# A change to a kernel

A Trainium2 kernel in raw Bass for eight cores. Each change is traced through the code before it is run; then its result is given, and at the end why.

## The inputs

From the reference program:

~~~python
D_MODEL = 1024
BATCH = 16
SEQ = 2048
DEPTH = 1
CONV_WIDTH = D_MODEL
CONV_KERNEL = 31
GLA_HEADS = 4
GLA_KEY_DIM = D_MODEL // 2
GLA_VAL_DIM = D_MODEL
GLA_DK = GLA_KEY_DIM // GLA_HEADS
GLA_DV = GLA_VAL_DIM // GLA_HEADS
GATE_RANK = 16
GATE_TEMP = 16.0
CHUNK = 64
EPS = 1e-6
IN_SIZES = (CONV_WIDTH, CONV_WIDTH, CONV_WIDTH,
            GLA_KEY_DIM, GLA_KEY_DIM, GLA_VAL_DIM, GATE_RANK, GLA_VAL_DIM,
            D_MODEL, D_MODEL)
IN_SPLITS = tuple(int(s) for s in np.cumsum(IN_SIZES)[:-1])
IN_WIDTH = int(sum(IN_SIZES))
kernel_name = "hybrid_conformer_conv_gla_gated_merge"
def setup_inputs(seed: int = 0) -> dict:
    key = jax.random.key(seed)
    ks = jax.random.split(key, 16)
    f32 = jnp.float32
    nrm = lambda k, shape, scale: jax.random.normal(k, shape, f32) * scale
    L = DEPTH
    return {
        "x": jax.random.normal(ks[0], (BATCH, SEQ, D_MODEL), f32),
        "norm_g": 1.0 + nrm(ks[1], (L, D_MODEL), 0.02),
        "w_in": nrm(ks[2], (L, D_MODEL, IN_WIDTH), D_MODEL ** -0.5),
        "conv_w": nrm(ks[3], (L, CONV_KERNEL, CONV_WIDTH), CONV_KERNEL ** -0.5),
        "conv_b": nrm(ks[4], (L, CONV_WIDTH), 0.02),
        "conv_ln_g": 1.0 + nrm(ks[5], (L, CONV_WIDTH), 0.02),
        "conv_ln_b": nrm(ks[6], (L, CONV_WIDTH), 0.02),
        "w_conv_out": nrm(ks[7], (L, CONV_WIDTH, D_MODEL), CONV_WIDTH ** -0.5),
        "gate_w2": nrm(ks[8], (L, GATE_RANK, GLA_KEY_DIM), GATE_RANK ** -0.5),
        "gate_b": nrm(ks[9], (L, GLA_KEY_DIM), 0.1),
        "gla_norm_g": 1.0 + nrm(ks[10], (L, GLA_DV), 0.02),
        "w_gla_out": nrm(ks[11], (L, GLA_VAL_DIM, D_MODEL), GLA_VAL_DIM ** -0.5),
        "w_out": nrm(ks[12], (L, D_MODEL, D_MODEL), D_MODEL ** -0.5),
        "final_g": 1.0 + nrm(ks[13], (D_MODEL,), 0.02),
    }
~~~

## The kernel

This version passes the check below. Parts that the changes do not touch are left out, as marked.

~~~python
import numpy as np
from contextlib import ExitStack
import concourse.bass as bass
import concourse.mybir as mybir
from concourse.bass_utils import run_bass_kernel_spmd
F32 = mybir.dt.float32
BF16 = mybir.dt.bfloat16
AF = mybir.ActivationFunctionType
ALU = mybir.AluOpType
D = 1024
SEQ = 2048
NCORE = 8
# ... lines 13 to 17 left out
KTAPS = 31
U_CG = lambda c: 2 * c
U_CV = lambda c: 2 * c + 1
# ... lines 21 to 28 left out
U_WCO = lambda c: 64 + G_ORDER.index(("co", c))
U_MG = lambda c: 64 + G_ORDER.index(("mg", c))
U_WGO = lambda c: 64 + G_ORDER.index(("go", c))
U_WO = lambda half: 88 + 4 * half
# ... lines 33 to 46 left out
class Weights:
    def __init__(self, n_tiles):
# ... lines 49 to 54 left out
        self.stage, self.stage_use, self.engine, self.cast = {}, {}, {}, {}
# ... lines 56 to 59 left out
        for g in range(n):
            sl = self.slot[g]
            self.prev[g] = last.get(sl)
            self.stores_before[g] = stored.get(sl)
# ... lines 64 to 71 left out
            elif not self.built[g]:
                way = (sl, self.fresh[g])
                landed[way] = landed.get(way, 0) + 1
# ... lines 75 to 79 left out
class Queue:
# ... lines 81 to 83 left out
    def wait_ge(self, sem, value):
        if value > self.passed.get(sem.name, 0):
            self.e.wait_ge(sem, value)
            self.passed[sem.name] = value
def nth(t, per, i):
    return t * per + i + 1
# ... lines 90 to 93 left out
def conv_bank(c):
    return (1, 2, 3, 0)[c % 4]
# ... lines 96 to 103 left out
def build_nc(n_tiles=NT):
# ... lines 105 to 107 left out
    pp_d = nc.dram_tensor("pp", [128, 56], F32, kind="ExternalInput").ap()
# ... lines 109 to 113 left out
    with ExitStack() as es:
        def sb(name, shape, dt):
            return es.enter_context(nc.sbuf_tensor("sb_" + name, shape, dt))
        def ps(name, shape, dt):
            return es.enter_context(nc.psum_tensor("ps_" + name, shape, dt))
        def sem(name):
            return es.enter_context(nc.semaphore(name))
        wglr = sb("wglr", [128, 256], BF16)
        identb = sb("identb", [128, 128], BF16)
        maskb = sb("maskb", [128, 128], BF16)
        onesb = sb("onesb", [128, 128], BF16)
        scanm = sb("scanm", [128, 512], BF16)
        Gn = sb("Gn", [128, D], F32)
        Gf = sb("Gf", [128, D], F32)
        pp = sb("pp", [128, 56], F32)
        gw2 = sb("gw2", [128, 512], BF16)
        glr = sb("glr", [128, 512], BF16)
        wn = sb("wn", [128, NB, 1024], BF16)
        wf = sb("wf", [128, NS, 1024], F32)
# ... lines 133 to 141 stand in the diff
        atm = big[:, 10752:11776].rearrange("p (c t) -> p c t", c=2)
        kts = big[:, 11776:13824].rearrange("p (h s t) -> p h s t", h=4, s=4)
        U1 = sb("U1", [128, 8, T], F32)
        sgr = sb("sgr", [128, 4, D], BF16)
        vT = sb("vT", [128, 4, D], BF16)
        yb = sb("yb", [128, 8, T], BF16)
        qs = sb("qs", [128, 4, T], BF16)
        ks = sb("ks", [128, 4, T], BF16)
        Tst = sb("Tst", [128, 4, 256], F32)
        Rbf = sb("Rbf", [128, 2, 4, 256], BF16)
        ssx = sb("ssx", [128, 16], F32)
        sso = sb("sso", [128, 4, 4], F32)
        tail = sb("tail", [128, 4], F32)
        gar = sb("gar", [128, 4, 4], F32)
        FP = sb("FP", [128, 10, 512], F32)
        HL = sb("HL", [128, 2, 512], BF16)
        sel = sb("sel", [128, 2, 128], BF16)
        junk = sb("junk", [128, 256], BF16)
        pb = [ps("pb%d" % i, [128, 512], F32) for i in range(6)]
        pb6 = ps("pb6", [128, 1024], BF16)
        pb = pb + [pb6, ps("pb7", [128, 512], F32)]
        y4 = yb[:].rearrange("p (s a) t -> p s (a t)", s=4)
        HP = sgr[:].rearrange("p s (a t) -> p (s a) t", a=2)
        fsq = qs[:].rearrange("p (k a) t -> p k (a t)", k=2)
# ... lines 166 to 173 stand in the diff
        def halves(ap):
            return ap.rearrange("p (q n) -> p q n", q=2)
        W = Weights(n_tiles)
        def by_half(ap, k):
            return ap.rearrange("p (h k m) -> p h k m", h=4, k=2)[:, :, k, :]
        def slot(g):
            return wn[:, W.slot[g], :]
        MU, RS = 8, 9
        x4 = FP[:, 0:4, :].rearrange("p a t -> p (a t)")
        f4 = FP[:, 4:8, :].rearrange("p a t -> p (a t)")
# ... lines 184 to 193 left out
        p_xt, p_gi, p_gz, p_cg, p_cv, p_v = [sem("p_" + n) for n in ("xt", "gi", "gz", "cg", "cv", "v")]
        p_cm, p_st, p_fs, p_qk, p_gr = [sem("p_" + n) for n in ("cm", "st", "fs", "qk", "gr")]
        p_sc, p_kt, p_o, p_kv, p_ot = [sem("p_" + n) for n in ("sc", "kt", "o", "kv", "ot")]
        p_cz, p_mc, p_wco, p_mg, p_wgo, p_wo = [sem("p_" + n) for n in ("cz", "mc", "wco", "mg", "wgo", "wo")]
        a_sqx, a_xt, a_gi, a_gz, a_ln, a_th = [sem("a_" + n) for n in ("sqx", "xt", "gi", "gz", "ln", "th")]
        a_ex, a_v, a_cu, a_cs, a_rs, a_si = [sem("a_" + n) for n in ("ex", "v", "cu", "cs", "rs", "si")]
        a_gr, a_kt, a_sqo, a_ot, a_cz, a_mc = [sem("a_" + n) for n in ("gr", "kt", "sqo", "ot", "cz", "mc")]
        a_mg, a_sqf, a_wc, a_hi = [sem("a_" + n) for n in ("mg", "sqf", "wc", "hi")]
# ... lines 202 to 208 stand in the diff
        c_id, c_cst, c_pp, c_gn, c_gf = [sem("c_" + n) for n in ("id", "cst", "pp", "gn", "gf")]
        s_wn = [sem("wn%d" % i) for i in range(NB)]
        s_wq = [sem("wq%d" % i) for i in range(NB)]
        s_wf = [sem("wf%d" % i) for i in range(NS)]
        s_ws = [sem("ws%d" % i) for i in range(NSTORE)]
        s_x0 = [sem("x0%d" % i) for i in range(2)]
# ... lines 215 to 221 stand in the diff
                return (p_cv if uid % 2 else p_cg), nth(t, 8, uid // 2)
            if uid < 20:
                return p_v, nth(t, 8, 3)
            if uid < 28:
                return p_cm, nth(t, 8, uid - 20)
# ... lines 227 to 236 left out
            if uid < 88:
                for c in range(8):
                    for of, done in ((U_WCO, p_wco), (U_MG, p_mg), (U_WGO, p_wgo)):
                        if of(c) == uid:
                            return done, nth(t, 8, c)
            return p_wo, nth(t, 8, 4 * ((uid - 88) // 4) + 3)
        def wait_h(q, t):
            q.wait_ge(a_xt, nth(t, 4, 3))
# ... lines 245 to 247 left out
            return s_ws[k % NSTORE], 16 * (k // NSTORE + 1)
        def cast_done(g):
            return (a_wc if W.engine[g] == "A" else d_wc), W.cast[g]
        def tensor_program(e):
            q = Queue(e)
            bank_free = {}
            turn = Turn()
            next_bank = turn.next
            def open_bank(b, sem, value):
                if b in bank_free:
                    q.wait_ge(*bank_free[b])
                bank_free[b] = (sem, value)
            def weights(t, uid):
                g = t * N_U + uid
                if g in W.stage:
                    q.wait_ge(*cast_done(g))
                elif W.built[g]:
                    q.wait_ge(d_bc, uid - U_CONV(0) + 1)
                else:
                    q.wait_ge((s_wq if W.fresh[g] else s_wn)[W.slot[g]], 16 * W.land[g])
                return slot(g)
            def project(t, uid, src, done, b):
                wap = weights(t, uid)
                for kc in range(8):
                    i = e.matmul(pb[b][:], lhsT=wap[:, kc * 128:(kc + 1) * 128], rhs=src[:, kc, :],
                                 start=(kc == 0), stop=(kc == 7))
                i.then_inc(done, 1)
# ... lines 275 to 280 stand in the diff
                q.wait_ge(d_hb, j + 1)
                open_bank(6, a_xt, j + 1)
                for c in range(8):
                    i = e.transpose(out=pb6[:, c * 128:(c + 1) * 128], in_=hb[:, s % 2, c * 128:(c + 1) * 128],
                                    identity=identb[:])
                i.then_inc(p_xt, 1)
            def gate_in(t):
# ... lines 288 to 290 left out
                open_bank(b, a_gi, t + 1)
                for kc in range(8):
                    p = kc % 4
                    i = e.matmul(pb[b][32 * p:32 * p + 32, :], lhsT=wglr[:, kc * 32:kc * 32 + 32],
                                 rhs=hT[:, t % 2, kc, :], start=(kc < 4), stop=(kc >= 4), tile_position=(0, 32 * p))
                i.then_inc(p_gi, 1)
            def gate_z(t):
                q.wait_ge(g_cst, 6)
                q.wait_ge(a_gi, t + 1)
                for h in range(4):
                    b = next_bank()
                    open_bank(b, a_gz, nth(t, 4, h))
                    e.matmul(pb[b][:], lhsT=gw2[:, h * 128:(h + 1) * 128], rhs=glr[:],
                             start=True, stop=True).then_inc(p_gz, 1)
# ... lines 305 to 314 stand in the diff
                    i = e.matmul(pb[b][:], lhsT=hT[:, t % 2, kc, s * 128:(s + 1) * 128],
                                 rhs=wap[:, (kc % 2) * 512:(kc % 2) * 512 + 512], start=(kc == 0), stop=(kc == 7))
                i.then_inc(done, 1)
            def values(t, half):
                for s in range(4):
# ... lines 320 to 322 left out
                    if half == 0 or s % 2 == 0:
                        open_bank(b, d_v, nth(t, 6, s if half == 0 else 4 + s // 2))
                    else:
                        open_bank(b, a_v, nth(t, 2, s // 2))
                    wide(t, U_V(half), s, p_v, b)
# ... lines 328 to 341 stand in the diff
                q.wait_ge(g_cst, 4)
                if p == 0:
                    open_bank(4, d_lo, t + 1)
                q.wait_ge(d_cc, nth(t, 8, 2 * p + 1))
                q.wait_ge(a_cs, nth(t, 8, 2 * p + 1))
                for k in range(4):
                    i = e.matmul(pb[4][32 * k:32 * k + 32, :], lhsT=onesb[:, 0:32], rhs=HP[:, 4 * (p % 2) + k, :],
                                 start=(p == 0), stop=(p == 3), tile_position=(0, 32 * k))
                i.then_inc(p_st, 1)
            def conv_means(t):
                q.wait_ge(g_sel, 5)
                for k, b, at in ((0, 5, 0), (1, 7, 2)):
                    open_bank(b, d_rs, nth(t, 3, at))
                    q.wait_ge(d_lo, t + 1)
                    i = e.matmul(pb[b][:], lhsT=sel[:, k, :], rhs=HL[:, 1, :], start=True, stop=True)
                i.then_inc(p_fs, 1)
            def scores(t, s):
                cs = slice(s * 128, (s + 1) * 128)
                q.wait_ge(d_qk, nth(t, 8, 7))
                open_bank(4, d_at, nth(t, 4, s))
                for h in range(4):
                    i = e.matmul(pb[4][:, h * 128:(h + 1) * 128], lhsT=ks[:, h, cs], rhs=qs[:, h, cs],
                                 start=True, stop=True)
                i.then_inc(p_sc, 1)
                open_bank(6, a_kt, nth(t, 4, s))
# ... lines 367 to 369 left out
            def attend(t, s):
# ... lines 371 to 375 left out
                open_bank(0, d_on, nth(t, 4, s))
                open_bank(1, d_on, nth(t, 4, s))
                for h in range(4):
                    o = pb[h // 2][:, (h % 2) * 256:(h % 2) * 256 + 256]
# ... lines 380 to 385 left out
                open_bank(2, d_T, nth(t, 16, 4 * s + 1))
                open_bank(3, d_T, nth(t, 16, 4 * s + 3))
                for h in range(4):
                    e.matmul(pb[2 + h // 2][:, (h % 2) * 256:(h % 2) * 256 + 256],
                             lhsT=kts[:, h, s, :], rhs=vT[:, s, h * 256:(h + 1) * 256],
                             start=True, stop=True).then_inc(p_kv, 1)
            def o_transposes(t, s):
                q.wait_ge(d_on, nth(t, 4, s))
                open_bank(6, a_ot, nth(t, 4, s))
# ... lines 395 to 398 left out
            def filler(t, i):
                b = next_bank()
                if i < 8:
                    open_bank(b, a_cz, nth(t, 8, i))
                    project_h(t, U_CZ(i), p_cz, b)
                else:
                    open_bank(b, a_mc, nth(t, 8, i - 8))
                    project_h(t, U_MC(i - 8), p_mc, b)
            def conv_out(t, c):
                b = next_bank()
                open_bank(b, d_wco, nth(t, 8, c))
                wap = weights(t, U_WCO(c))
                for kc in range(8):
                    q.wait_ge(d_cz, nth(t, 8, kc))
                    i = e.matmul(pb[b][:], lhsT=wap[:, kc * 128:(kc + 1) * 128], rhs=aconv[:, kc, :],
                                 start=(kc == 0), stop=(kc == 7))
                i.then_inc(p_wco, 1)
            def merge_gate(t, c):
                b = next_bank()
                open_bank(b, a_mg, nth(t, 8, c))
                project_h(t, U_MG(c), p_mg, b)
            def gla_out(t, c):
                b = next_bank()
                wait_agla(q, t)
                open_bank(b, d_wgo, nth(t, 8, c))
                project(t, U_WGO(c), agla, p_wgo, b)
            def out_part(t, half, s, b, k0, k1):
                for kc in range(k0, k1):
                    wap = weights(t, U_WO(half) + kc // 2)
                    q.wait_ge(g_yb, nth(t, 8, kc))
                    i = e.matmul(pb[b][:], lhsT=yb[:, kc, s * 128:(s + 1) * 128],
                                 rhs=wap[:, (kc % 2) * 512:(kc % 2) * 512 + 512], start=(kc == 0), stop=(kc == 7))
                if k1 == 8:
                    i.then_inc(p_wo, 1)
            def out_all(t, half, s):
                b = next_bank()
                open_bank(b, d_add, nth(t, 8, 4 * half + s))
# ... lines 436 to 438 left out
            for t in range(n_tiles):
# ... lines 440 to 450 left out
                for h in range(8):
                    b = conv_bank(h)
                    open_bank(b, d_qk, nth(t, 8, h))
                    project_h(t, U_Q(h) if h < 4 else U_K(h - 4), p_qk, b)
# ... lines 455 to 458 left out
                for i in range(8):
                    b = conv_bank(i)
                    if i == 7:
                        scores(t, 0)
                    open_bank(b, a_gr, nth(t, 8, i))
# ... lines 464 to 492 left out
                for s in range(2):
                    open_bank(b01[s], d_add, nth(t, 8, s))
# ... lines 495 to 503 left out
        def scalar_program(e):
# ... lines 505 to 508 left out
            def casts(t, uid):
                while turn_cast["next"] < len(W.staged) and W.staged[turn_cast["next"]] <= t * N_U + uid + LEAD:
# ... lines 511 to 519 left out
                    q.wait_ge(c_pp, 16)
                    for k in range(2):
                        i = e.activation(out=by_half(slot(g), k), in_=by_half(wf[:, W.stage[g], :], k), func=AF.Copy,
                                         scale=pp[:, 24 + k:25 + k])
# ... lines 524 to 532 left out
            def x_evict(t, s):
                q.wait_ge(p_xt, nth(t, 4, s))
                e.activation(out=hT[:, t % 2, :, s * 128:(s + 1) * 128],
                             in_=pb6[:].rearrange("p (c t) -> p c t", c=8), func=AF.Copy).then_inc(a_xt, 1)
            def gate_in(t):
                b = next_bank()
                q.wait_ge(p_gi, t + 1)
                e.activation(out=glr[:], in_=pb[b][:], func=AF.Copy).then_inc(a_gi, 1)
            def gate_z(t):
                q.wait_ge(c_pp, 16)
# ... lines 543 to 545 left out
                for h in range(4):
                    b = next_bank()
                    q.wait_ge(p_gz, nth(t, 4, h))
                    e.activation(out=FP[:, 4 + h, :], in_=pb[b][:], func=AF.Exp, scale=-1.0,
                                 bias=pp[:, 32 + h:33 + h]).then_inc(a_gz, 1)
                q.wait_ge(a_gz, nth(t, 4, 3))
                e.activation(out=f4, in_=f4, func=AF.Ln, bias=1.0).then_inc(a_ln, 1)
# ... lines 553 to 560 left out
            def filler(t, i):
                b = next_bank()
                if i < 8:
                    q.wait_ge(p_cz, nth(t, 8, i))
                    e.activation(out=halves(aconv[:, i, :]), in_=phases(pb[b][:]), func=AF.Silu).then_inc(a_cz, 1)
                else:
                    q.wait_ge(p_mc, nth(t, 8, i - 8))
                    e.activation(out=yb[:, i - 8, :], in_=pb[b][:], func=AF.Tanh, scale=0.5).then_inc(a_mc, 1)
            def o_evict(t, s):
                q.wait_ge(p_ot, nth(t, 4, s))
                e.activation(out=agla[:, :, s * 128:(s + 1) * 128], in_=pb6[:].rearrange("p (c t) -> p c t", c=8),
                             func=AF.Copy).then_inc(a_ot, 1)
            def conv_evict(t, c):
                b = conv_bank(c)
                q.wait_ge(p_cm, nth(t, 8, c))
                if c >= 4:
                    q.wait_ge(s_rm[c // 2 - 2], 32 * (t + 1))
                for r in range(2):
                    i = e.activation(out=stg[:, c // 2 % 2, r, c % 2, :], in_=pb[b][:, 256 * r:256 * r + 256],
                                     func=AF.Identity, scale=0.5, bias=pp[:, 40 + 2 * c + r:41 + 2 * c + r])
                i.then_inc(a_cu, 1)
            def conv_square(t, c):
                q.wait_ge(s_rm[c // 2], 32 * (t + 1))
                if c >= 4:
                    q.wait_ge(p_st, nth(t, 4, c // 2 - 2))
                elif t > 0:
                    q.wait_ge(d_on, nth(t - 1, 4, 3))
                else:
                    q.wait_ge(d_bc, 8)
                    q.wait_ge(g_cst, 7)
                e.activation(out=HP[:, 4 * (c // 2 % 2) + 2 * (c % 2) + 1, :], in_=U1[:, c, :],
                             func=AF.Square).then_inc(a_cs, 1)
            def v_evict(t, s):
                q.wait_ge(p_v, nth(t, 8, 4 + s))
                e.activation(out=vT[:, s, 512:1024], in_=pb[value_bank(4 + s)][:], func=AF.Copy).then_inc(a_v, 1)
            def ln_silu(t, c):
                casts(t, U_Q(0) + c + (3 if c >= 4 else 0))
                q.wait_ge(d_lm, nth(t, 8, c))
                e.activation(out=U1[:, c, :], in_=U1[:, c, :], func=AF.Silu, scale=pp[:, 8 + c:9 + c],
                             bias=pp[:, 16 + c:17 + c]).then_inc(a_si, 1)
            def gate_r(t, i):
# ... lines 602 to 604 left out
                e.activation(out=sgr[:, i % 4, i // 4 * 512:i // 4 * 512 + 512], in_=pb[conv_bank(i)][:],
# ... lines 606 to 610 left out
            def o_squares(t, s):
                for h in range(4):
                    q.wait_ge(p_o, nth(t, 16, 4 * s + h // 2 * 2 + 1))
                    q.wait_ge(a_sqo, 16 * t + 4 * s + h)
                    e.activation(out=junk[:], in_=pb[h // 2][:, (h % 2) * 256:(h % 2) * 256 + 256],
# ... lines 616 to 621 left out
            for t in range(n_tiles):
                more = t + 1 < n_tiles
                for c in range(8):
                    casts(t, U_CG(c))
                    b = next_bank()
                    next_bank()
                    q.wait_ge(p_cg, nth(t, 8, c))
                    if c >= 2:
                        q.wait_ge(d_u, nth(t, 8, c - 2))
# ... lines 631 to 635 left out
                    e.activation(out=FP[:, 8 + c % 2, :], in_=pb[b][:], func=AF.Tanh, scale=0.5).then_inc(a_th, 1)
# ... lines 637 to 641 left out
                q.wait_ge(d_sub, nth(t, 4, 3))
                q.wait_ge(d_gar, nth(t, 3, 2))
                e.activation(out=f4, in_=x4, func=AF.Exp, scale=1.0 / 16.0)
                e.activation(out=x4, in_=x4, func=AF.Exp, scale=-1.0 / 16.0).then_inc(a_ex, 1)
                e.activation(out=gar[:], in_=gar[:], func=AF.Exp, scale=-1.0 / 16.0).then_inc(a_ex, 1)
                for s in range(4):
# ... lines 648 to 654 stand in the diff
                casts(t, U_V(1) + 1)
                conv_square(t, 2)
                conv_square(t, 3)
                v_evict(t, 1)
                casts(t, U_V(1) + 2)
                conv_square(t, 4)
# ... lines 661 to 666 left out
                e.activation(out=HL[:, 0, :], in_=pb[4][:], func=AF.Copy, scale=pp[:, 36:37]).then_inc(a_hi, 1)
                q.wait_ge(d_rs, nth(t, 3, 2))
                e.activation(out=FP[:, RS, :], in_=FP[:, RS, :], func=AF.Ln, bias=pp[:, 30:31]).then_inc(a_rs, 1)
                q.wait_ge(a_rs, nth(t, 2, 0))
                e.activation(out=FP[:, RS, :], in_=FP[:, RS, :], func=AF.Exp, scale=-0.5).then_inc(a_rs, 1)
# ... lines 672 to 697 left out
                for c in range(8):
# ... lines 699 to 706 left out
                    e.activation(out=FP[:, c % 4, :], in_=pb[b][:], func=AF.Tanh, scale=0.5).then_inc(a_mg, 1)
# ... lines 708 to 731 left out
        def vector_program(e):
# ... lines 733 to 735 left out
            def constants():
                q.wait_ge(c_id, 16)
                e.tensor_copy(out=identb[:], in_=FP[:, 8, 0:128]).then_inc(d_cst, 1)
                q.wait_ge(c_pp, 16)
                e.tensor_scalar(out=pp[:, 32:36], in0=pp[:, 32:36], scalar1=-1.0, scalar2=0.0,
                                op0=ALU.mult, op1=ALU.add).then_inc(d_cst, 1)
            turn_cast = {"next": 0}
            def casts(t, uid):
                while turn_cast["next"] < len(W.staged) and W.staged[turn_cast["next"]] <= t * N_U + uid + LEAD:
# ... lines 745 to 753 left out
                    q.wait_ge(c_pp, 16)
                    for k in range(2):
                        i = e.tensor_scalar(out=by_half(slot(g), k), in0=by_half(wf[:, W.stage[g], :], k),
                                            scalar1=pp[:, 24 + k:25 + k], scalar2=1.0, op0=ALU.mult, op1=ALU.mult)
                    i.then_inc(d_wc, 1)
            def conv_weights(c):
# ... lines 760 to 764 left out
                e.tensor_tensor(out=slot(g).rearrange("p (k m q) -> p k m q", k=32, q=2),
                                in0=taps[:, c, :, :].unsqueeze(2).to_broadcast([128, 32, 16, 2]),
                                in1=delta.unsqueeze(1).unsqueeze(3).to_broadcast([128, 32, 16, 2]),
                                op=ALU.mult).then_inc(d_bc, 1)
            def x_norm(t, s):
# ... lines 770 to 774 left out
                e.scalar_tensor_tensor(out=hb[:, s % 2, :], in0=xin(t, s), scalar=ssx[:, col:col + 1],
                                       in1=Gn[:], op0=ALU.mult, op1=ALU.mult).then_inc(d_hb, 1)
            def glu(t, c):
                next_bank()
                b = next_bank()
                j = 8 * t + c
                q.wait_ge(a_th, j + 1)
                q.wait_ge(p_cv, j + 1)
# ... lines 783 to 791 stand in the diff
                e.tensor_tensor_scan(out=FP[:, 4 + h, :], data0=scanm[:], data1=FP[:, 4 + h, :], initial=0.0,
                                     op0=ALU.mult, op1=ALU.add).then_inc(d_sc, 1)
            def decay_sub(t, h):
                a = slice(4 * h, 4 * h + 4)
                q.wait_ge(d_sc, nth(t, 4, h))
# ... lines 797 to 800 left out
            def chunk_decays(t):
# ... lines 802 to 807 left out
                e.tensor_tensor(out=gar[:, :, 1:4], in0=ref[:, :, 1:4], in1=tl[:, :, 0:3],
                                op=ALU.add).then_inc(d_gar, 1)
                q.wait_ge(g_ms, 2 * (t // TPS + 1))
                e.tensor_tensor(out=gar[:, :, 0:1], in0=ref[:, :, 0:1], in1=tail[:].unsqueeze(2),
                                op=ALU.add).then_inc(d_gar, 1)
                q.wait_ge(d_gar, nth(t, 3, 1))
                e.tensor_copy(out=tail[:].unsqueeze(2), in_=tl[:, :, 3:4]).then_inc(d_gar, 1)
            def v_evict(t, half, s):
# ... lines 816 to 821 stand in the diff
                    q.wait_ge(p_st, nth(t, 4, c // 2 - 2))
                elif t > 0:
                    q.wait_ge(a_gr, nth(t - 1, 8, 7))
                else:
                    q.wait_ge(g_cst, 7)
                e.tensor_copy(out=HP[:, 4 * (c // 2 % 2) + 2 * (c % 2), :], in_=U1[:, c, :]).then_inc(d_cc, 1)
            def sums_rest(t):
# ... lines 829 to 831 left out
                e.tensor_tensor(out=HL[:, 1, :], in0=pb[4][:], in1=HL[:, 0, :], op=ALU.subtract).then_inc(d_lo, 1)
            def conv_stats(t):
                q.wait_ge(p_fs, t + 1)
                e.tensor_copy(out=FP[:, MU, :], in_=pb[5][:]).then_inc(d_rs, 1)
                q.wait_ge(d_rs, nth(t, 3, 0))
                e.tensor_tensor(out=FP[:, RS, :], in0=FP[:, MU, :], in1=FP[:, MU, :], op=ALU.mult).then_inc(d_rs, 1)
                q.wait_ge(d_rs, nth(t, 3, 1))
                e.tensor_tensor(out=FP[:, RS, :], in0=pb[7][:], in1=FP[:, RS, :], op=ALU.subtract).then_inc(d_rs, 1)
            def ln_scale(t, c):
                q.wait_ge(g_ln, nth(t, 8, c))
                q.wait_ge(a_rs, nth(t, 2, 1))
                e.tensor_tensor(out=U1[:, c, :], in0=U1[:, c, :], in1=FP[:, RS, :], op=ALU.mult).then_inc(d_lm, 1)
            def qk(t, h):
                b = conv_bank(h)
# ... lines 846 to 849 left out
                if h < 4:
                    e.scalar_tensor_tensor(out=qs[:, h, :], in0=pb[b][:], scalar=float(128 ** -0.5), in1=FP[:, h, :],
                                           op0=ALU.mult, op1=ALU.mult).then_inc(d_qk, 1)
                else:
                    e.tensor_tensor(out=ks[:, h - 4, :], in0=pb[b][:], in1=FP[:, h, :],
                                    op=ALU.mult).then_inc(d_qk, 1)
            def conv_gate(t, i):
                q.wait_ge(a_si, nth(t, 8, i))
                q.wait_ge(a_cz, nth(t, 8, i))
                e.tensor_tensor(out=aconv[:, i, :], in0=U1[:, i, :], in1=aconv[:, i, :],
                                op=ALU.mult).then_inc(d_cz, 1)
            def mask(t, s):
# ... lines 862 to 865 left out
                e.tensor_tensor(out=atm[:, s % 2, :].rearrange("p (h t) -> p h t", h=4),
                                in0=pb[4][:].rearrange("p (h t) -> p h t", h=4),
                                in1=maskb[:].unsqueeze(1).to_broadcast([128, 4, 128]),
                                op=ALU.mult).then_inc(d_at, 1)
            def state(t, s):
                q.wait_ge(a_ex, nth(t, 2, 1))
                for h in range(4):
# ... lines 873 to 876 left out
                    e.scalar_tensor_tensor(out=Tst[:, h, :], in0=Tst[:, h, :], scalar=gar[:, h, s:s + 1],
                                           in1=pb[2 + h // 2][:, (h % 2) * 256:(h % 2) * 256 + 256],
                                           op0=ALU.mult, op1=ALU.add).then_inc(d_T, 1)
            def o_norm(t, s):
# ... lines 881 to 884 left out
                for h in range(4):
                    i = e.scalar_tensor_tensor(out=on[:, s % 2, h * 256:(h + 1) * 256],
                                               in0=pb[h // 2][:, (h % 2) * 256:(h % 2) * 256 + 256],
                                               scalar=sso[:, s, h:h + 1], in1=sgr[:, s, h * 256:(h + 1) * 256],
                                               op0=ALU.mult, op1=ALU.mult)
                i.then_inc(d_on, 1)
            def conv_out(t, c):
# ... lines 892 to 899 left out
                e.scalar_tensor_tensor(out=phases(FP[:, 4 + c % 4, :]), in0=phases(yb[:, c, :]), scalar=1.0,
                                       in1=halves(pb[b][:]), op0=ALU.add, op1=ALU.mult).then_inc(d_wco, 1)
            def gla_out(t, c):
# ... lines 903 to 905 left out
                e.scalar_tensor_tensor(out=FP[:, c % 4, :], in0=FP[:, c % 4, :], scalar=1.0, in1=pb[b][:],
                                       op0=ALU.add, op1=ALU.mult).then_inc(d_wgo, 1)
            def add(t, half, s, b):
                q.wait_ge(s_xr[s], 16 * (t + 1))
                q.wait_ge(p_wo, nth(t, 8, 4 * half + s))
                e.scalar_tensor_tensor(out=U1[:, 2 * s + half, :], in0=pb[b][:], scalar=0.5,
                                       in1=U1[:, 2 * s + half, :], op0=ALU.mult, op1=ALU.add).then_inc(d_add, 1)
            def fin(t, s):
# ... lines 914 to 916 left out
                e.scalar_tensor_tensor(out=u1v(s), in0=u1v(s), scalar=ssx[:, col:col + 1], in1=Gf[:],
                                       op0=ALU.mult, op1=ALU.mult).then_inc(d_fin, 1)
# ... lines 919 to 922 left out
            for t in range(n_tiles):
                more = t + 1 < n_tiles
                if t > 0:
                    fin(t - 1, 2)
                for c in range(8):
                    casts(t, U_CG(c))
# ... lines 929 to 932 left out
                    if t > 0 and c == 0:
                        fin(t - 1, 3)
# ... lines 935 to 945 left out
                for s in range(4):
                    casts(t, U_V(0) + s)
                    if t == 0:
                        conv_weights(2 * s)
                    v_evict(t, 0, s)
                    if t == 0:
# ... lines 952 to 957 stand in the diff
                    conv_cast(t, 2 * s + 1)
                    if s % 2 == 0:
                        v_evict(t, 1, s)
                for h in range(8):
                    casts(t, U_Q(0) + h)
# ... lines 963 to 999 left out
                for s in range(2):
                    casts(t, U_WO(0) + 2 * s)
                    add(t, 0, s, next_bank())
# ... lines 1003 to 1005 left out
                for s in (2, 3):
                    casts(t, U_WO(0) + s)
                    add(t, 0, s, next_bank())
                for s in range(4):
                    casts(t, U_WO(1) + s)
                    add(t, 1, s, next_bank())
                    if s >= 2:
                        fin(t, s - 2)
                if not more:
                    fin(t, 2)
                    fin(t, 3)
        def pool_program(e):
# ... lines 1018 to 1040 left out
                    e.memset(sel[32 * k:32 * k + 32, k % 2, :], 1.0 / (16 * D)).then_inc(g_sel, 1)
            def sequence_start(t):
                if t > 0:
                    q.wait_ge(d_T, 16 * t)
                    q.wait_ge(d_gar, 3 * t)
                e.memset(Tst[:], 0.0).then_inc(g_ms, 1)
# ... lines 1047 to 1054 stand in the diff
                    q.wait_ge(d_u, 8 * t)
                    e.tensor_copy(out=uh[:, :, 0:15], in_=uh[:, :, 256:271]).then_inc(g_hs, 1)
            def small_weights():
                q.wait_ge(c_cst, 16)
                e.tensor_copy(out=wglr[:], in_=cst[:, 256:512]).then_inc(g_cst, 1)
                e.tensor_copy(out=gw2[:], in_=cst[:, 512:1024]).then_inc(g_cst, 1)
                e.tensor_copy(out=maskb[:], in_=cst[:, 128:256]).then_inc(g_cst, 1)
            def rsqrt_x(t, s):
                col = (4 * t + s) % 8
                q.wait_ge(c_pp, 16)
                q.wait_ge(a_sqx, nth(t, 4, s))
                e.tensor_scalar(out=ssx[:, col:col + 1], in0=ssx[:, col:col + 1], scalar1=1.0 / D, scalar2=EPS,
                                op0=ALU.mult, op1=ALU.add).then_inc(g_x0, 1)
                q.wait_ge(g_x0, nth(t, 4, s))
                e.tensor_tensor(out=ssx[:, col:col + 1], in0=ssx[:, col:col + 1], in1=pp[:, 26:27],
                                op=ALU.pow).then_inc(g_rx, 1)
            def state_bf16(t, s):
                j = 4 * t + s
                for h in range(4):
# ... lines 1074 to 1080 left out
                    e.tensor_scalar(out=Rbf[:, j % 2, h, :], in0=Tst[:, h, :], scalar1=gar[:, h, s:s + 1],
                                    scalar2=1.0, op0=ALU.mult, op1=ALU.mult).then_inc(g_rbf, 1)
            def rsqrt_o(t, s):
                q.wait_ge(a_sqo, nth(t, 16, 4 * s + 3))
                e.tensor_scalar(out=sso[:, s, :], in0=sso[:, s, :], scalar1=1.0 / 256, scalar2=EPS,
                                op0=ALU.mult, op1=ALU.add).then_inc(g_s0, 1)
                q.wait_ge(g_s0, nth(t, 4, s))
                e.tensor_tensor(out=sso[:, s, :], in0=sso[:, s, :], in1=pp[:, 26:30],
                                op=ALU.pow).then_inc(g_rso, 1)
            def merge(t, c):
                q.wait_ge(d_wco, nth(t, 8, c))
                q.wait_ge(d_wgo, nth(t, 8, c))
                e.tensor_tensor(out=yb[:, c, :], in0=FP[:, 4 + c % 4, :], in1=FP[:, c % 4, :],
                                op=ALU.add).then_inc(g_yb, 1)
            def rsqrt_f(t, s):
                col = 8 + (t * 4 + s) % 8
                q.wait_ge(a_sqf, nth(t, 4, s))
                e.tensor_scalar(out=ssx[:, col:col + 1], in0=ssx[:, col:col + 1], scalar1=1.0 / D, scalar2=EPS,
                                op0=ALU.mult, op1=ALU.add).then_inc(g_f0, 1)
                q.wait_ge(g_f0, nth(t, 4, s))
                e.tensor_tensor(out=ssx[:, col:col + 1], in0=ssx[:, col:col + 1], in1=pp[:, 26:27],
# ... lines 1102 to 1113 left out
            for t in range(n_tiles):
# ... lines 1115 to 1118 left out
                for c in range(8):
                    fetch(t, U_CV(c))
                fetch(t, U_Q(0) + 1)
                q.wait_ge(d_rs, nth(t, 3, 0))
                for c in range(8):
# ... lines 1124 to 1128 left out
                    e.tensor_tensor(out=U1[:, c, :], in0=U1[:, c, :], in1=FP[:, MU, :],
# ... lines 1130 to 1154 left out
        def sync_program(e):
# ... lines 1156 to 1182 left out
            def store_weights(at):
                while stored[0] < min(at + 2, EARLY):
                    g = stored[0]
                    stored[0] += 1
                    if W.keep[g]:
                        if W.built[g]:
                            q.wait_ge(d_bc, g - U_CONV(0) + 1)
# ... lines 1190 to 1196 left out
                        e.dma_start(out=w_b[g % N_U], in_=slot(g)).then_inc(s_ws[k % NSTORE], 16)
            def load_x(t, s):
                j = 4 * t + s
                r0 = t * T + s * 128
                if t > 0:
                    q.wait_ge(d_hb, j - 1)
# ... lines 1203 to 1218 stand in the diff
                    e.dma_start(out=U1[:, 2 * k:2 * k + 2, 256 * g:256 * g + 256],
                                in_=stg[g::2, k % 2, :, :, :].rearrange("p r c n -> p (r c) n")).then_inc(s_rm[k], 16)
            def load_residual(t, s):
                r0 = t * T + s * 128
                q.wait_ge(d_cz, nth(t, 8, 2 * s + 1))
                e.dma_start(out=u1v(s), in_=x_d[r0:r0 + 128, :]).then_inc(s_xr[s], 16)
            def store(t, s):
                r0 = t * T + s * 128
                q.wait_ge(d_fin, nth(t, 4, s))
                e.dma_start(out=out_d[r0:r0 + 128, :], in_=u1v(s)).then_inc(s_out[s], 16)
            load_x(0, 0)
            e.dma_start(out=FP[:, 8, 0:128], in_=cst_d[:, 0:128]).then_inc(c_id, 16)
            e.dma_start(out=pp[:], in_=pp_d).then_inc(c_pp, 16)
# ... lines 1232 to 1239 left out
            for t in range(n_tiles):
                more = t + 1 < n_tiles
                for c in range(8):
                    load_weights(t, U_CV(c))
                    if t > 0 and c == 0:
                        store(t - 1, 0)
                        store(t - 1, 1)
# ... lines 1247 to 1256 stand in the diff
                    regroup(t, k)
                    load_weights(t, U_CONV(2 * k + 2) - 1)
                for uid in range(U_V(1), U_CZ(0)):
                    load_weights(t, uid)
                for s in range(4):
# ... lines 1262 to 1285 left out
            block.gpsimd(pool_program)
            block.sync(sync_program)
    return nc
def _unit(W, col0, ncols, width):
    blk = np.zeros((1024, width), np.float32)
# ... lines 1291 to 1298 stand in the diff
    by_m = _conv_rows().reshape(128)
    for c in range(8):
        w[U_CG(c)] = _unit(w_in[:, o_cgate + c * 128 + by_m], 0, 128, 128)
        w[U_CV(c)] = _unit(w_in[:, o_cval + c * 128 + by_m], 0, 128, 128)
        w[U_CZ(c)] = _unit(w_in, o_cz + c * 128, 128, 128)
# ... lines 1304 to 1311 left out
        for uid, W, o in ((U_V(half), w_in, o_v), (U_GR(half), w_in, o_gr), (U_WO(half), w_out, 0)):
            w[uid:uid + 4] = _unit(W, o + 512 * half, 512, 512).reshape(128, 4, 1024).transpose(1, 0, 2)
    return w
def _const_tables():
    j = np.arange(128)[:, None]
    i = np.arange(128)[None, :]
    ident = (j == i).astype(np.float32)
    le = (j <= i).astype(np.float32)
    return np.concatenate([ident, le], axis=1).astype(np.float32)
def _prep_inputs(x, norm_g, w_in, conv_w, conv_b, conv_ln_g, conv_ln_b, w_conv_out,
                 gate_w2, gate_b, gla_norm_g, w_gla_out, w_out, final_g):
    f = lambda a: np.ascontiguousarray(np.asarray(a, dtype=np.float32))
    x = f(x)
    w = _pack_weights(f(w_in)[0], f(w_conv_out)[0], f(w_gla_out)[0], f(w_out)[0])
    pp = np.zeros((128, 56), np.float32)
    rows = np.arange(128)
    for c in range(8):
        for r in range(2):
            pp[:, 40 + 2 * c + r] = f(conv_b)[0][c * 128 + 2 * (rows // 2) + r]
    pp[:, 8:16] = f(conv_ln_g)[0].reshape(8, 128).T
    pp[:, 16:24] = f(conv_ln_b)[0].reshape(8, 128).T
    pp[:, 24:26] = f(gla_norm_g)[0].reshape(2, 128).T
    pp[:, 26:30] = -0.5
    pp[:, 30] = EPS
    pp[:, 36] = rows % 32 >= 16
    pp[:, 32:36] = f(gate_b)[0].reshape(4, 128).T
# ... lines 1338 to 1353 stand in the diff
    }
    xs = x.reshape(NCORE, TOK_CORE, D)
    return [dict(shared, x=np.ascontiguousarray(xs[c])) for c in range(NCORE)]
def kernel(x, norm_g, w_in, conv_w, conv_b, conv_ln_g, conv_ln_b, w_conv_out,
           gate_w2, gate_b, gla_norm_g, w_gla_out, w_out, final_g):
    in_maps = _prep_inputs(x, norm_g, w_in, conv_w, conv_b, conv_ln_g, conv_ln_b, w_conv_out,
# ... lines 1360 to 1362 left out
    out = np.stack([np.asarray(r["out"], dtype=np.float32) for r in res.results], axis=0)
    return out.reshape(16, SEQ, D)
~~~

## The check

Each version is built for the chip and then run in the instruction-level simulator with its race detector on. The run must end, and the outputs must be finite and agree with the reference within bounds. A version can fail by a data race, a semaphore race, a deadlock, NaN or inf, wrong values, a read of memory that it has not written, or a refusal by the build. The simulator fills memory that was never written with NaN and refuses most reads of bytes that still belong to an earlier tile. The race detector takes semaphore waits and drains, with what follows from them, as order. Queue order serves between TensorE's matmuls and transposes, except in the row-tile case below; on another engine it does not order a compute instruction's write after an earlier compute instruction's read, whatever the distance. It also counts as data races, when nothing orders them, two engines on one PSUM bank and 32-partition quadrant, reads included; two matmuls from different row tiles of one tiling mode into one bank and quadrant; and two Pool instructions in which different Q7 cores both read or both write the same 16 partitions, the cores being counted from each operand's start partition. A wait on an engine's compute instruction covers its earlier compute instructions. Most reads of SBUF or PSUM bytes last written under another tensor's name are refused, padding included.

## Change 1, to the kernel above

~~~diff
--- before.py
+++ after.py
@@ -133,9 +133,9 @@
         xa = sb("xa", [128, 2, D], F32)
         hb = sb("hb", [128, 2, D], BF16)
         hT = sb("hT", [128, 2, 8, T], BF16)
-        u = sb("u", [128, 4, 2, 2, 272], BF16)
+        u = sb("u", [128, 8, 2, 272], BF16)
         big = sb("big", [128, 8 * 4 * 544], BF16)
-        u8 = big[:].rearrange("p (k m n) -> p k m n", k=4, m=8)
+        u4 = big[:].rearrange("p (c m n) -> p c m n", c=8, m=4)
         aconv = big[:, 0:4096].rearrange("p (c t) -> p c t", c=8)
         agla = big[:, 4352:8448].rearrange("p (c t) -> p c t", c=8)
         on = big[:, 8704:10752].rearrange("p (c t) -> p c t", c=2)
@@ -166,8 +166,8 @@
         cst = sgr[:].rearrange("p s t -> p (s t)").bitcast(F32)
         taps = cst[:, 1024:1536].rearrange("p (c k q) -> p c k q", c=8, q=2)
         delta = cst[:, 1536:1552]
-        uh = u[:].rearrange("p k q c n -> p (k q c) n")
-        ur = u[:].rearrange("p k q c n -> p k q (c n)")
+        uh = u[:].rearrange("p c h n -> p (c h) n")
+        ur = u[:].rearrange("p c h n -> p c (h n)")
         stg = xa[:].rearrange("p s (r c n) -> p s r c n", r=2, c=2)
         def phases(ap):
             return ap.rearrange("p (n q) -> p q n", q=2)
@@ -202,7 +202,7 @@
         d_cst, d_hb, d_sc, d_sub, d_gar, d_u = [sem("d_" + n) for n in ("cst", "hb", "sc", "sub", "gar", "u")]
         d_v, d_cc, d_rs, d_lm, d_qk, d_at = [sem("d_" + n) for n in ("v", "cc", "rs", "lm", "qk", "at")]
         d_T, d_on, d_cz, d_wco, d_wgo, d_add = [sem("d_" + n) for n in ("T", "on", "cz", "wco", "wgo", "add")]
-        d_fin, d_wc, d_bc, d_lo = [sem("d_" + n) for n in ("fin", "wc", "bc", "lo")]
+        d_fin, d_wc, d_bc, d_lo, d_cu = [sem("d_" + n) for n in ("fin", "wc", "bc", "lo", "cu")]
         g_x0, g_rx, g_ms, g_hs, g_ln = [sem("g_" + n) for n in ("x0", "rx", "ms", "hs", "ln")]
         g_rbf, g_s0, g_rso, g_yb, g_f0, g_rf = [sem("g_" + n) for n in ("rbf", "s0", "rso", "yb", "f0", "rf")]
         g_cst, g_sel = sem("g_cst"), sem("g_sel")
@@ -215,7 +215,7 @@
         s_xa = [sem("xa%d" % i) for i in range(2)]
         s_xr = [sem("xr%d" % i) for i in range(4)]
         s_out = [sem("o%d" % i) for i in range(4)]
-        s_u8 = [sem("u8s%d" % i) for i in range(4)]
+        s_u4 = [sem("u4s%d" % i) for i in range(8)]
         s_rm = [sem("rm%d" % i) for i in range(4)]
         def unit_done(t, uid):
             if uid < 16:
@@ -275,6 +275,17 @@
             def project_h(t, uid, done, b):
                 wait_h(q, t)
                 project(t, uid, hT[:, t % 2], done, b)
+            def project_phases(t, uid, done, b):
+                wait_h(q, t)
+                wap = weights(t, uid)
+                for r in range(2):
+                    for kc in range(8):
+                        k = kc * 128 + r * 64
+                        for f in range(2):
+                            i = e.matmul(pb[b][64 * f:64 * f + 64, 256 * r:256 * r + 256], lhsT=wap[:, k:k + 64],
+                                         rhs=phases(hT[:, t % 2, kc, :])[:, f, :], start=(kc == 0), stop=(kc == 7),
+                                         tile_position=(0, 64 * f))
+                i.then_inc(done, 1)
             def x_transposes(t, s):
                 j = 4 * t + s
                 q.wait_ge(d_cst, 1)
@@ -305,10 +316,10 @@
             def glu(t, c):
                 b = next_bank()
                 open_bank(b, a_th, nth(t, 8, c))
-                project_h(t, U_CG(c), p_cg, b)
+                project_phases(t, U_CG(c), p_cg, b)
                 b = next_bank()
                 open_bank(b, d_u, nth(t, 8, c))
-                project_h(t, U_CV(c), p_cv, b)
+                project_phases(t, U_CV(c), p_cv, b)
             def wide(t, uid, s, done, b):
                 for kc in range(8):
                     wap = weights(t, uid + kc // 2)
@@ -328,14 +339,14 @@
             def conv(t, c):
                 b = conv_bank(c)
                 wap = weights(t, U_CONV(c))
-                q.wait_ge(s_u8[c // 2], 128 * (t + 1))
-                open_bank(b, a_cu, nth(t, 8, c))
+                q.wait_ge(s_u4[c], 64 * (t + 1))
+                open_bank(b, d_cu if c % 2 else a_cu, nth(t, 4, c // 2))
                 for r in range(2):
                     for j in range(4):
                         for g in range(4):
                             k = (4 * r + g) * 128 + j * 32
                             i = e.matmul(pb[b][32 * g:32 * g + 32, 256 * r:256 * r + 256], lhsT=wap[:, k:k + 32],
-                                         rhs=u8[:, c // 2, 4 * r + g, 272 * (c % 2) + 4 * j:272 * (c % 2) + 4 * j + 256], start=(j == 0), stop=(j == 3),
+                                         rhs=u4[:, c, g, 272 * r + 4 * j:272 * r + 4 * j + 256], start=(j == 0), stop=(j == 3),
                                          tile_position=(0, 32 * g))
                 i.then_inc(p_cm, 1)
             def conv_sums(t, p):
@@ -648,7 +659,8 @@
                     casts(t, U_V(0) + s)
                 for c in range(8):
                     casts(t, U_CONV(c))
-                    conv_evict(t, c)
+                    if c % 2 == 0:
+                        conv_evict(t, c)
                 casts(t, U_V(1))
                 conv_square(t, 0)
                 conv_square(t, 1)
@@ -783,9 +795,9 @@
                 q.wait_ge(g_hs, t + 1)
                 q.wait_ge(g_cst, 3)
                 if t > 0:
-                    q.wait_ge(s_u8[c // 2], 128 * t)
-                e.scalar_tensor_tensor(out=u[:, c // 2, :, c % 2, 15:271], in0=phases(FP[:, 8 + c % 2, :]), scalar=1.0,
-                                       in1=phases(pb[b][:]), op0=ALU.add, op1=ALU.mult).then_inc(d_u, 1)
+                    q.wait_ge(s_u4[c], 64 * t)
+                e.scalar_tensor_tensor(out=u[:, c, :, 15:271], in0=halves(FP[:, 8 + c % 2, :]), scalar=1.0,
+                                       in1=halves(pb[b][:]), op0=ALU.add, op1=ALU.mult).then_inc(d_u, 1)
             def decay_scan(t, h):
                 q.wait_ge(a_ln, t + 1)
                 q.wait_ge(g_cst, 2)
@@ -816,6 +828,16 @@
                 q.wait_ge(p_v, nth(t, 8, 4 * half + s))
                 e.tensor_copy(out=vT[:, s, half * 512:(half + 1) * 512],
                               in_=pb[value_bank(4 * half + s)][:]).then_inc(d_v, 1)
+            def conv_evict(t, c):
+                b = conv_bank(c)
+                q.wait_ge(p_cm, nth(t, 8, c))
+                q.wait_ge(c_pp, 16)
+                if c >= 4:
+                    q.wait_ge(s_rm[c // 2 - 2], 32 * (t + 1))
+                for r in range(2):
+                    i = e.tensor_scalar(out=stg[:, c // 2 % 2, r, 1, :], in0=pb[b][:, 256 * r:256 * r + 256], scalar1=0.5,
+                                        scalar2=pp[:, 40 + 2 * c + r:41 + 2 * c + r], op0=ALU.mult, op1=ALU.add)
+                i.then_inc(d_cu, 1)
             def conv_cast(t, c):
                 q.wait_ge(s_rm[c // 2], 32 * (t + 1))
                 if c >= 4:
@@ -952,6 +974,8 @@
                         conv_weights(2 * s + 1)
                 for c in range(8):
                     casts(t, U_CONV(c))
+                    if c % 2:
+                        conv_evict(t, c)
                 for s in range(4):
                     casts(t, U_V(1) + s)
                     conv_cast(t, 2 * s)
@@ -1047,8 +1071,8 @@
                 e.memset(tail[:], 0.0).then_inc(g_ms, 1)
             def halo(t):
                 if t > 0:
-                    for k in range(4):
-                        q.wait_ge(s_u8[k], 128 * t)
+                    for c in range(8):
+                        q.wait_ge(s_u4[c], 64 * t)
                 if t % TPS == 0:
                     e.memset(uh[:, :, 0:15], 0.0).then_inc(g_hs, 1)
                 else:
@@ -1203,16 +1227,16 @@
                     for k in range(4):
                         q.wait_ge(s_rm[k], 32 * t)
                 e.dma_start(out=xin(t, s), in_=x_d[r0:r0 + 128, :]).then_inc(x_landed(t, s)[0], 16)
-            def shift(t, k):
+            def shift(t, c):
                 q.wait_ge(g_hs, t + 1)
-                q.wait_ge(d_u, nth(t, 8, 2 * k + 1))
+                q.wait_ge(d_u, nth(t, 8, c))
                 if t > 0:
                     q.wait_ge(p_wgo, nth(t - 1, 8, 7))
-                for g in (0, 4, 1, 5, 2, 6, 3, 7):
-                    e.dma_start(out=u8[g::8, k, :, 0:540],
-                                in_=ur[:, k, g % 2, g // 2:g // 2 + 540]).then_inc(s_u8[k], 16)
+                for g in range(4):
+                    e.dma_start(out=u4[g::4, c, :, 0:540], in_=ur[:, c, g:g + 540]).then_inc(s_u4[c], 16)
             def regroup(t, k):
-                q.wait_ge(a_cu, nth(t, 8, 2 * k + 1))
+                q.wait_ge(a_cu, nth(t, 4, k))
+                q.wait_ge(d_cu, nth(t, 4, k))
                 if t > 0:
                     q.wait_ge(s_out[k], 16 * t)
                 for g in range(2):
@@ -1247,10 +1271,10 @@
                         store(t - 1, 2)
                     if t > 0 and c == 1:
                         store(t - 1, 3)
-                    if c in (2, 4, 6):
-                        shift(t, c // 2 - 1)
+                    if c > 0:
+                        shift(t, c - 1)
                 load_weights(t, U_V(0))
-                shift(t, 3)
+                shift(t, 7)
                 for uid in range(U_V(0), U_CONV(0)):
                     load_weights(t, uid)
                 for k in range(4):
@@ -1291,8 +1315,8 @@
     blk[:, :ncols] = W[:, col0:col0 + ncols]
     return blk.reshape(8, 128, width).transpose(1, 0, 2).reshape(128, 8 * width)
 def _conv_rows():
-    ch, b = np.arange(16)[:, None], np.arange(8)[None, :]
-    return 2 * (16 * (b % 4) + ch) + b // 4
+    r, ch, m = np.arange(2)[:, None, None], np.arange(16)[None, :, None], np.arange(4)[None, None, :]
+    return 2 * (16 * m + ch) + r
 def _pack_weights(w_in, w_conv_out, w_gla_out, w_out):
     w = np.zeros((N_U, 128, 1024), np.float32)
     o_cval, o_cgate, o_cz, o_q, o_k, o_v, o_glr, o_gr, o_mc, o_mg = 0, 1024, 2048, 3072, 3584, 4096, 5120, 5136, 6160, 7184
@@ -1338,16 +1362,17 @@
     gw2 = np.zeros((128, 512), np.float32)
     for q in range(4):
         gw2[32 * q:32 * q + 16] = f(gate_w2)[0]
-    taps = np.zeros((16, 8, 8, 8, 4, 2), np.float32)
+    taps = np.zeros((2, 16, 4, 8, 2, 4, 4, 2), np.float32)
     cw = f(conv_w)[0].reshape(KTAPS, 8, 128)[:, :, _conv_rows()]
-    for s in range(8):
-        for j in range(4):
-            for q in range(2):
-                k = 8 * j + s - q
-                if 0 <= k < KTAPS:
-                    taps[:, s, :, :, j, q] = cw[k].transpose(1, 0, 2)
+    for f0 in range(2):
+        for g in range(4):
+            for j in range(4):
+                for q in range(2):
+                    k = 8 * j + 2 * g + f0 - q
+                    if 0 <= k < KTAPS:
+                        taps[f0, :, g, :, :, :, j, q] = cw[k].transpose(2, 0, 1, 3)
     taps = taps.reshape(128, 512)
-    delta = np.repeat(np.eye(16, dtype=np.float32), 8, axis=0)
+    delta = np.tile(np.repeat(np.eye(16, dtype=np.float32), 4, axis=0), (2, 1))
     cst = np.concatenate([_const_tables(), _unit(f(w_in)[0], 5120, 16, 32), gw2, taps, delta], axis=1)
     shared = {
         "w": w, "pp": pp, "ng": f(norm_g)[0], "fg": f(final_g), "cst": cst,
~~~

### Trace

1. The diff, in order.
 - `u` becomes [128,8,2,272]; `u8` becomes `u4`, a (c=8, m=4, n=544) view of `big`. `uh` and `ur` follow.
 - New semaphore `d_cu`; `s_u8[4]` becomes `s_u4[8]`.
 - New `project_phases`, used by the tensor `glu` for CG and CV.
 - `conv` waits `s_u4[c]`, opens its bank on `d_cu` or `a_cu`, and reads `u4`.
 - Scalar evicts only even c. Vector gets its own `conv_evict` for odd c, in its `casts(t, U_CONV(c))` loop.
 - Vector `glu` writes `u[:, c, :, 15:271]` through `halves`.
 - `halo`, `shift` and `regroup` get new waits; `shift` runs per c.
 - Host side: `_conv_rows`, `taps`, `delta`.

2. Sizes. `u` was 4·2·2·272 = 4352 elements and is now 8·2·272 = 4352. `big` keeps 17408 = 8·4·544. `uh` still has 16 rows of 272, so the halo slices keep their shape. Five semaphores are added; the printed lists give about 109 plus the NB, NS and NSTORE rings against the 256 on the core, of which some are reserved. SBUF does not grow.

3. `project_phases`, accumulation. For r=0, kc=0, both f start: f=0 on partitions 0–63, f=1 on 64–127, columns 0–255. They lie in different quadrants, so neither start clears the other's bits. Does the r=1 start (columns 256–511) harm r=0? It clears bits over the whole bank in those quadrants, but both r=0 groups reached kc=7 first, and the Trainium skill's PSUM page says bits are cleared and data kept. The tiles (0,0) and (0,64) are column tiles with K=128, so no row-tile conflict exists. The last matmul increments, and matmuls complete in program order.

4. `project_phases`, values. The weight column is r·64 + 4ch + m for channel 2(16m+ch)+r, matching `_conv_rows().reshape(128)` in order (r, ch, m). The moving operand `phases(...)[:, f, :]` is [128,256] with times 2n+f. So PSUM partition 64f+4ch+m, column 256r+n holds that channel at time 2n+f. Tanh is elementwise over 512 columns. `halves` gives [128,2,256] on both inputs and `u[:, c, :, 15:271]` is [128,2,256]: shapes agree.

5. `shift`. Destination `u4[g::4, c, :, 0:540]` is [32,4,540] and the source [128,540], 69120 elements each. Source partition 4i+m goes to partition 4i+g, block m; with i=16f+ch this is u at phase f, advanced by g columns. For g=3 the source ends at column 542 of 544. Column 271 of a half is read but not written by `glu`; who writes it? The flattened `uh` rows have the same column 271, which the old `ur` ranges read too. Its initialisation is among left-out Pool lines, and `glu` waits `g_cst` ≥ 3 before `d_u`. Partitions step through dim 0 only.

6. `conv`. Read range 272r+4j to +256: at most 272+12+256 = 540, all written. Column n of block m, tap block j, shift g is time 2(4j+n+g−15)+f = 2n+8j+2g+f−30. For output 2n+q the tap is k = 8j+2g+f−q, exactly the host's `8 * j + 2 * g + f0 - q`. Tap block index (4r+m)·4+j equals the flattening of (r,m,j) in `taps`. The integer-and-slice index gives (ch,c,r,m); `cw[k]` is (c,r,ch,m), transposed (2,0,1,3) to (ch,c,r,m). `delta` row 64f+4ch+g selects ch. Output row 32m+2ch+q matches bias row `2 * (rows // 2) + r`.

7. Counts. Four DMAs of 16 give 64 per tile on `s_u4[c]`; waits are 64(t+1) in `conv`, 64t in `glu` and `halo`. Every wait is for a full total. `a_cu` and `d_cu` each rise four times per tile; c=1 gives `d_cu` 4t+1, c=7 gives 4t+4, and `regroup(t,k)` waits 4t+k+1 on both. A left-out wait on `a_cu` at the old count cannot be checked.

8. Reuse of `u` and `big`. `glu` at t=1, c=0 waits `s_u4[0]` ≥ 64 before overwriting, and `g_hs` ≥ 2 covers halo's read of 256:271. `shift(t,c)` overwrites `big` after `p_wgo` of c=7 in t−1; earlier PE reads of `aconv`, `agla`, `on`, `atm` and `kts` precede it in PE order.

9. Vector `conv_evict`, legality and banks. `tensor_scalar` reads one fp32 PSUM input and a [P,1] pointer, and writes fp32 SBUF: 0.5·x+bias as ScalarE did, with `c_pp` waited. Odd c uses banks 2 and 0, even c 1 and 3, so ACT and DVE never share a bank here. `conv(5)` reopens bank 2 after `d_cu` 4t+1.

10. The `stg` bytes alias `xa`. For c=1 Vector writes slot 0 with only `p_cm` waited. Could x reads be open? PE waited `d_hb` for every s in `x_transposes`, and `x_norm` needs Pool's result, which needs `a_sqx`. So `p_cm` carries both reads. For c=5, `s_rm[0]` ≥ 32(t+1) covers slot 0's regroup. The next `load_x` waits all `s_rm`, and those wait `d_cu`. Scalar's c%2=0 half is disjoint.

11. Does Vector now block? `conv_evict(5)` waits `regroup(0)`, which needs evicts 0 and 1, both earlier on their queues. Conv weights at t=0 are all built before this loop. Casts at `U_CONV(1)` now precede `d_cu` 1, and Sync loads further units only after `regroup(0)`; ScalarE's old `a_cu` already stood behind its own casts at that position. The loading lookahead is left out, so Vector's share of the casts is not fully provable, but nothing printed makes a cycle.

12. Sync's `shift(t, c-1)` at c=1 waits `d_u` for c=0, after `store(t-1,3)`, whose `fin` Vector issues in its c=0 trip. Neither depends on a later Sync step that is printed.

13. No fault was found. The riskiest access is Vector's write of `stg` over `xa`, closed by `q.wait_ge(p_cm, nth(t, 8, c))` behind PE's `d_hb` waits. The remaining doubt is left-out cast and load timing. The forecast is a pass.

Verdict before the run: it passes the check (chance of passing: 82 in 100).

### Result

The version passed the check. It also gave the right result on a Trainium2 chip.

## Why change 1 passed

A near version failed with a data race:

~~~text
PsumBankConflict: PSUM bank conflict (core 0): DVE READ(ps_pb1) and the earlier Activation READ(ps_pb1) both use PSUM bank 1, partitions 0-31, and nothing orders them: the earlier instruction is Activation instruction #26 and engine DVE is only synchronized with Activation instructions through #22.
Prior Instruction I-14409 : ACT Activation out=[dt.float32@sb_xa_set:[[2048, 128], [1, 256]]] in=[dt.float32@ps_pb1_set:[[512, 128], [1, 256]], dt.float32@sb_pp_set+40:[[56, 128], [1, 1]], 0.5, 0] func=ActivationFunctionType.Identity  update:S[a_cu]++1
[cut]
~~~

From that version to this one (the hunks that bear on the fault; 3 others are left out):

~~~diff
--- before.py
+++ after.py
@@ -587,6 +587,8 @@
                 if c >= 4:
                     q.wait_ge(s_rm[c // 2 - 2], 32 * (t + 1))
-                e.activation(out=stg[:, c // 2 % 2, 0, c % 2, :], in_=pb[b][:, 0:256], func=AF.Identity, scale=0.5,
-                             bias=pp[:, 40 + 2 * c:41 + 2 * c]).then_inc(a_cu, 1)
+                for r in range(2):
+                    i = e.activation(out=stg[:, c // 2 % 2, r, c % 2, :], in_=pb[b][:, 256 * r:256 * r + 256],
+                                     func=AF.Identity, scale=0.5, bias=pp[:, 40 + 2 * c + r:41 + 2 * c + r])
+                i.then_inc(a_cu, 1)
             def conv_square(t, c):
                 q.wait_ge(s_rm[c // 2], 32 * (t + 1))
@@ -658,5 +660,6 @@
                 for c in range(8):
                     casts(t, U_CONV(c))
-                    conv_evict(t, c)
+                    if c % 2 == 0:
+                        conv_evict(t, c)
                 casts(t, U_V(1))
                 conv_square(t, 0)
@@ -832,6 +835,8 @@
                 if c >= 4:
                     q.wait_ge(s_rm[c // 2 - 2], 32 * (t + 1))
-                e.tensor_scalar(out=stg[:, c // 2 % 2, 1, c % 2, :], in0=pb[b][:, 256:512], scalar1=0.5,
-                                scalar2=pp[:, 41 + 2 * c:42 + 2 * c], op0=ALU.mult, op1=ALU.add).then_inc(d_cu, 1)
+                for r in range(2):
+                    i = e.tensor_scalar(out=stg[:, c // 2 % 2, r, 1, :], in0=pb[b][:, 256 * r:256 * r + 256], scalar1=0.5,
+                                        scalar2=pp[:, 40 + 2 * c + r:41 + 2 * c + r], op0=ALU.mult, op1=ALU.add)
+                i.then_inc(d_cu, 1)
             def conv_cast(t, c):
                 q.wait_ge(s_rm[c // 2], 32 * (t + 1))
@@ -970,5 +975,6 @@
                 for c in range(8):
                     casts(t, U_CONV(c))
-                    conv_evict(t, c)
+                    if c % 2:
+                        conv_evict(t, c)
                 for s in range(4):
                     casts(t, U_V(1) + s)
~~~

The easiest break is the eviction of the convolution banks, which now runs on two engines. The code keeps them apart by bank: `conv_bank` gives `(1, 2, 3, 0)[c % 4]`, ScalarE evicts only under `if c % 2 == 0:` (banks 1 and 3) and VectorE only under `if c % 2:` (banks 2 and 0). Each engine reads both 256-column halves of its own bank.

The near version called `conv_evict` on both engines for every c. ScalarE read `pb[b][:, 0:256]` and VectorE read `pb[b][:, 256:512]` of the same bank. Both waited on the matmul, neither on the other.

The message names bank 1, partitions 0-31, and Activation instruction I-14409, whose bias is `sb_pp_set+40`, so c = 0. The VectorE instruction is not printed in full; likely it is the `tensor_scalar` on the other half.

Disjoint columns and two reads do not help. The checker's stated rule counts two engines on one PSUM bank and 32-partition quadrant, reads included, and the Trainium skill's PSUM page reports the same collision on trn2. That the near version would collide on a chip was not run.

The trace in hindsight. The forecast was right. Step 9 decided it: "so ACT and DVE never share a bank here", by parity of c, which is what the near version lacked. Steps 5, 7, 10 and 11 leaned on left-out lines: the initialisation of column 271, any other wait on `a_cu`, the `xin` view, and the load lookahead. The pass settles those for the simulated run: no unwritten read, no stale count, no race, no deadlock. Step 13 ranked the write of `stg` over `xa` as riskiest; the near run shows the bank split was a place that really broke.

To carry over. When eviction of matmul results is shared between ScalarE and VectorE, check that the split is by PSUM bank or quadrant, or ordered by a wait; a split by columns of one bank collides even when both engines only read.
